# A change to a kernel

A Trainium2 kernel in raw Bass. Each change is traced through the code before it is run; then its result is given, and at the end why.

## The inputs

From the reference program:

~~~python
D_MODEL = 1024
BATCH = 1
SEQ = 256
DEPTH = 2
GRID_W = 64
CTX_LEN = 256
HEAD_DIM = 64
ATTN_SCALE = HEAD_DIM ** -0.5
CONV_A_CH = D_MODEL // 2
CONV_A_WIDTH = 31
CONV_B_CH = D_MODEL // 2
CONV_B_WIDTH = 3
CONV_SPLITS = [CONV_A_CH, 2 * CONV_A_CH, 2 * CONV_A_CH + CONV_B_CH, 2 * CONV_A_CH + 2 * CONV_B_CH]
CONV_IN_COLS = 2 * CONV_A_CH + 3 * CONV_B_CH
CONV_OUT_ROWS = CONV_A_CH + CONV_B_CH
GQA_Q_HEADS = (D_MODEL // 2) // HEAD_DIM
GQA_KV_HEADS = GQA_Q_HEADS // 4
NA_HEADS = (D_MODEL // 2) // HEAD_DIM
NA_WIN_ROWS = 8
NA_WIN_COLS = 16
Q_BLOCK = 128
ROPE_THETA = 10000.0
ROPE_AXIS_DIM = HEAD_DIM // 2
Q_COLS_C = GQA_Q_HEADS * HEAD_DIM
KV_COLS_C = GQA_KV_HEADS * HEAD_DIM
COLS_D = NA_HEADS * HEAD_DIM
ATTN_SPLITS = [Q_COLS_C, Q_COLS_C + KV_COLS_C, Q_COLS_C + 2 * KV_COLS_C,
               Q_COLS_C + 2 * KV_COLS_C + COLS_D, Q_COLS_C + 2 * KV_COLS_C + 2 * COLS_D]
ATTN_IN_COLS = Q_COLS_C + 2 * KV_COLS_C + 3 * COLS_D
N_GROUPS = 4
DEPTH_2 = 1
def setup_inputs(seed=0):
    out = dict(first_inputs(seed))
    for name, value in second_inputs(seed + 1).items():
        if name != "x":
            out[name + "_2"] = value
    return out
def setup_inputs(seed=0):
    import zlib
    import numpy as np
    out = dict(_drawn_inputs(seed))
    spreads = {}
    factors = {'ctx': 5.836,
     'ada_b': 4.859,
     'conv_a_dw_b': 8.0,
     'conv_a_ln_g': 8.0,
     'conv_a_ln_b': 8.0,
     'q_norm_g': 8.0,
     'k_norm_g': 8.0,
     'na_rel_bias': 8.0,
     'router_b1': 8.0,
     'router_b2': 8.0,
     'b_mod_2': 5.639,
     'norm1_g_2': 6.861,
     'ssm_a_re_2': 64.0,
     'ssm_a_im_2': 64.0,
     'ssm_log_dt_2': 64.0,
     'ssm_b_re_2': 64.0,
     'ssm_b_im_2': 64.0,
     'ssm_c_re_2': 64.0,
     'ssm_c_im_2': 64.0,
     'b_ssm_glu_2': 47.168,
     'kv_norm_g_2': 8.0,
     'idx_k_norm_g_2': 8.0,
     'norm2_g_2': 3.901}
    for name, (base, spread) in spreads.items():
        noise = np.random.default_rng([zlib.crc32(name.encode()), seed]).standard_normal(out[name].shape)
        drawn = base * np.exp(spread * noise) if base else spread * noise
        out[name] = jnp.asarray(drawn.astype(out[name].dtype))
    for name, factor in factors.items():
        out[name] = (out[name] * factor).astype(out[name].dtype)
    return out
~~~

## The kernel

This version passes the check below. Parts that the changes do not touch are left out, as marked.

~~~python
from contextlib import ExitStack
import numpy as np
import concourse.bass as bass
from concourse import mybir
# ... lines 5 to 10 stand in the diff
D = 1024
KD = D // P
SEQ = 256
TOK = 2 * SEQ
HD = 64
HEADS = 8
# ... lines 17 to 27 stand in the diff
LN_EPS = 1e-5
RMS_EPS = 1e-6
SCALE = HD ** -0.5
# ... lines 31 to 44 left out
    for name, width in widths.items():
# ... lines 46 to 48 left out
PARAM_AT, PARAM_W = places(PARAM)
CONST_AT, CONST_W = places(CONST)
class Count:
    def __init__(self, sem):
        self.sem, self.n = sem, 0
    def __call__(self, ins):
        self.n += 1
        return ins.then_inc(self.sem, 1)
def weight_chunks(w):
# ... lines 58 to 60 left out
    def cols(ap, edges):
        return [rows(ap, a, b) for a, b in zip(edges, edges[1:])]
    six = list(range(0, 6 * D + 1, 512))
    before = [rows_ for i in (0, 1) for rows_ in cols(w["ada_w"][i], six)] + cols(w["w_mod_2"][0], six)
    before += cols(w["conv_w_in"][0], range(0, 2561, 512)) + cols(w["conv_w_out"][0], [0, 512, 1024])
    middle = cols(w["attn_w_in"][0], [0, 512, 768, 1280, 1792, 2304]) + cols(w["attn_w_out"][0], [0, 512, 1024])
    after = cols(w["w_in_2"][0], [0, 512, 1024, 1476, 1988, 2500, 3012, 3524])
# ... lines 68 to 74 left out
def two_blocks(nc, w, out):
    before, middle, after = weight_chunks(w)
    per_moe = 3 * NE
    start = {"before": 0, "moe0": len(before), "middle": len(before) + per_moe}
    start["moe1"] = start["middle"] + len(middle)
# ... lines 80 to 86 stand in the diff
                sems[name] = ctx.enter_context(nc.semaphore(name))
            return sems[name]
        ring = sb("ring", RING * SLOT)
# ... lines 90 to 104 stand in the diff
            return t[:, off:off + a * b].rearrange("p (a b) -> p a b", a=a)
        def v4(t, off, a, b, c):
            return t[:, off:off + a * b * c].rearrange("p (a b c) -> p a b c", a=a, b=b)
        def pr(name, i=0, n=None):
            a, width = PARAM_AT[name]
            return par[:, a + i:a + (width if n is None else i + n)]
        def cn(name, i=0, n=None):
            a, width = CONST_AT[name]
            return con[:, a + i:a + (width if n is None else i + n)]
        X = v3(x_t, 0, KD, TOK)
        H = v3(h_t, 0, KD, TOK)
        ident = cn("ident")
        cond_s = v3(sm, 0, 8, 2)
        cond2_s = sm[:, 16:24]
        MOD = [v3(mods, 0, 48, 2), v3(mods, 96, 48, 2), v3(mods, 192, 48, 1)]
# ... lines 120 to 123 left out
        v_full, v_free, a_full, a_free = sem("v_full"), sem("v_free"), sem("a_full"), sem("a_free")
        slot_loaded = [sem(f"slot_loaded{i}") for i in range(RING)]
# ... lines 126 to 131 stand in the diff
        PW, QW = SEQ + 2 * PAD, SEQ + 2
# ... lines 133 to 148 stand in the diff
        prob = [b3[:, 1024 + 512 * i:1536 + 512 * i] for i in range(2)]
        prob_t = [v3(b3, 2048 + 512 * i, 4, P) for i in range(2)]
        bias = [v3(b3, 3072 + 512 * i, 2, SEQ) for i in range(2)]
        logit = [b3[:, 4096 + 512 * i:4608 + 512 * i] for i in range(2)]
# ... lines 153 to 159 stand in the diff
        sgb, misc = v3(b12, 4096, KD, SEQ), v3(b12, 6144, 2, 452)
        qi_t, ckv_t, ki_t = v3(b12, 7048, 2, SEQ), b12[:, 7560:7816], b12[:, 7816:8072]
# ... lines 162 to 184 left out
        def _(pe):
            lane = {"v": 0, "a": 0}
            def group(which, emit, b=None):
                n = lane[which]
                full, free, banks = (v_full, v_free, V_BANKS) if which == "v" else (a_full, a_free, A_BANKS)
                if n >= 4:
                    pe.wait_ge(free, n - 3)
                emit(banks[n % 4]).then_inc(full, 1)
                lane[which] = n + 1
            def taken():
                pe.wait_ge(v_free, lane["v"])
                if lane["a"]:
                    pe.wait_ge(a_free, lane["a"])
# ... lines 198 to 201 left out
            def mark(name):
                marks[name] = (lane["v"], lane["a"])
            def sum_k(o, lhs, rhs, nk):
# ... lines 205 to 220 stand in the diff
                for m in range(ncols // P):
                    group(lanes[m % len(lanes)],
                          lambda b: sum_k(b[:, 0:ntok], lambda k: wt[:, k, m * P:(m + 1) * P], rhs, nk))
                done_with(n)
            def token_out(n, which, lhs, tiles, ncols):
                loaded(n)
                wt = chunk(n, KD, ncols)
# ... lines 228 to 235 left out
            def transposes(b, pieces):
                for o, i in pieces:
                    last = pe.transpose(b[0:i.shape[-1], o:o + i.shape[0]], i, ident[0:i.shape[0], 0:i.shape[0]])
                return last
            def moe(layer, tiles):
                n0 = start[f"moe{layer}"]
                ntok = tiles * P
# ... lines 243 to 252 stand in the diff
                        last = sum_k(b[:, 36 * t:36 * t + 36], lambda k: H[:, k, t * P:(t + 1) * P],
# ... lines 254 to 259 stand in the diff
                        for s in range(min(t + 1, tiles)):
                            tri = cn("before") if s == t else ones_c[:, :]
                            last = pe.matmul(b[:, NE * t:NE * t + NE], tri, sel[:, s, :],
                                             start=(s == 0), stop=(s == min(t, tiles - 1)))
# ... lines 264 to 274 stand in the diff
                        cs = [n0 + 3 * j + i for i in range(3)]
# ... lines 276 to 328 stand in the diff
            for j, which in enumerate("vaaav"):
                channel_out(n + j, which, lambda k: H[:, k, :], KD, 512, TOK)
# ... lines 331 to 475 left out
            for c in range(6):
                loaded(n + 24 + c)
                ks = range(4 * c, min(4 * c + 4, KF))
                wt = chunk(n + 24 + c, len(ks), D)
                for kk, k in enumerate(ks):
                    for m in range(KD):
                        last = pe.matmul(bank[m][:, 0:SEQ], wt[:, kk, m * P:(m + 1) * P], f_hid[:, k, :],
                                         start=(k == 0), stop=(k == KF - 1))
                        if k == KF - 1:
                            last.then_inc(sem("down_full"), 1)
            pe.wait_ge(sem("rms3_sum0"), 1)
            pe.matmul(bank[0][:, 0:SEQ], ones_d[:, :], ln_s[0][:, 0:SEQ], start=True, stop=True).then_inc(sem("rms3_full"), 1)
# ... lines 488 to 494 left out
        def _(dv):
            step = Count(sem("dve_step"))
            taken = Count(v_free)
            def done():
# ... lines 499 to 502 left out
            def full():
                dv.wait_ge(v_full, taken.n + 1)
                return V_BANKS[taken.n % 4]
            def do(ins):
                step(ins)
                done()
            def tt(o, a, b, op):
# ... lines 510 to 519 stand in the diff
                    step(dv.tensor_scalar(m, m, 1.0, None, ALU.add))
                done()
            def modulate(i, part, event):
                for k in range(KD):
                    ins = dv.tensor_scalar(H[:, k, 0:SEQ], X[:, k, 0:SEQ], mod(i, part + 1, k, 0), mod(i, part, k, 0),
                                           ALU.mult, ALU.add)
                ins.then_inc(sem(event), 1)
# ... lines 527 to 529 left out
            def layer_norm(name, z, nk, ntok, sq, event):
                s = [x[:, 0:ntok] for x in ln_s]
                k_sum(s[0], z, ntok).then_inc(sem(f"{name}_sum0"), 1)
# ... lines 533 to 536 left out
                k_sum(s[0], sq, ntok).then_inc(sem(f"{name}_sum1"), 1)
                b = full()
                taken(dv.tensor_scalar(s[1], b[:, 0:ntok], LN_EPS, None, ALU.add))
                dv.wait_ge(sem(f"{name}_root"), 1)
                do(dv.reciprocal(s[1], s[2]))
# ... lines 542 to 550 stand in the diff
                done()
                l1, l2 = route[:, 0:tiles, 0:NG], route[:, 0:tiles, NG:36]
# ... lines 553 to 564 left out
                tt(four[1], l1, to4(g[0]), ALU.subtract).then_inc(sem(f"group_shift{layer}"), 1)
# ... lines 566 to 583 left out
                tt(g[4], g[3], g[2], ALU.subtract).then_inc(sem(f"pair_shift{layer}"), 1)
# ... lines 585 to 587 left out
                dv.wait_ge(sem(f"pair_exp{layer}"), 1)
                do(dv.tensor_scalar(g[6], g[5], 1.0, None, ALU.add))
# ... lines 590 to 595 stand in the diff
                do(tt(gt, gt, tm, ALU.add))
                b = full()
# ... lines 598 to 605 left out
                for c in range(1, ntok // CAP):
                    do(dv.tensor_scalar(nch[2], nch[0], float(c * CAP), None, ALU.is_gt))
                    do(tt(nch[1], nch[1], nch[2], ALU.add))
# ... lines 609 to 651 stand in the diff
                layer_norm(f"ln{i}", X[:, :, 0:ntok], KD, ntok, v3(b12, 4096, KD, TOK)[:, :, 0:ntok], f"x_hat{i}")
                dv.wait_ge(sem(f"x_normed{i}"), 1)
            dv.memset(ones_d[:, :], 1.0 / D).then_inc(sem("ones"), 1)
# ... lines 655 to 662 left out
            modulation(0, "ada_b0")
            modulation(1, "ada_b1")
# ... lines 665 to 678 stand in the diff
            done()
            for tap in range(TAPS):
                for m in range(4):
                    o = a_val[:, m, :].rearrange("p (s n) -> p s n", s=2)
                    src = ya_pad[:, m, :, tap:tap + SEQ]
                    wt = pr("dwa", m * TAPS + tap, 1)
                    if tap == 0:
                        step(dv.tensor_scalar(o, src, wt, pr("dw_b", m, 1), ALU.mult, ALU.add))
                    else:
                        dv.wait_ge(step.sem, step.n - 3)
# ... lines 689 to 695 stand in the diff
                    (taken if s_ else step)(ins)
            done()
            for tap in range(3):
                for m in range(4):
                    o = a_sig[:, m, :].rearrange("p (s n) -> p s n", s=2)
                    src = cb_pad[:, m, :, tap:tap + SEQ]
                    wt = pr("dwb", m * 3 + tap, 1)
# ... lines 703 to 710 left out
            dv.wait_ge(a_free, marks["y_conv"][1])
# ... lines 712 to 1055 left out
        def _(ac):
            taken = Count(a_free)
            def full():
                ac.wait_ge(a_full, taken.n + 1)
                return A_BANKS[taken.n % 4]
            def act(o, i, f, **kw):
                return ac.activation(o, i, f, **kw)
            def modulate(i, part, event):
                for k in range(KD):
                    ins = act(H[:, k, SEQ:TOK], X[:, k, SEQ:TOK], ACT.Identity, scale=mod(i, part + 1, k, 1),
                              bias=mod(i, part, k, 1))
                ins.then_inc(sem(event), 1)
            def root(name, ntok):
                if name == "rms3":
                    ac.wait_ge(sem("rms3_var"), 1)
                else:
                    ac.wait_ge(v_free, marks[name][0])
                act(ln_s[2][:, 0:ntok], ln_s[1][:, 0:ntok], ACT.Sqrt).then_inc(sem(f"{name}_root"), 1)
            def gain(i, j, ntok, g_name, b_name):
                root(f"ln{i}", ntok)
                ac.wait_ge(sem(f"x_hat{i}"), 1)
                for k in range(KD):
                    ins = act(X[:, k, 0:ntok], X[:, k, 0:ntok], ACT.Identity, scale=pr(g_name, 8 * j + k, 1),
                              bias=pr(b_name, 8 * j + k, 1))
                ins.then_inc(sem(f"x_normed{i}"), 1)
                ac.wait_ge(sem(f"x_normed{i}"), 1)
            def gated(i, part, ntok, o):
                for m in range(KD):
                    b = full()
                    for src in range(ntok // SEQ):
                        ins = act(o[:, m, src * SEQ:(src + 1) * SEQ], b[:, src * SEQ:(src + 1) * SEQ], ACT.Copy,
                                  scale=mod(i, part, m, src))
# ... lines 1088 to 1117 stand in the diff
                        ins = act(H[:, k, src * SEQ:(src + 1) * SEQ], acc[:, k, src * SEQ:(src + 1) * SEQ], ACT.Copy,
                                  scale=mod(layer, 5, k, src))
                ins.then_inc(sem(f"y_moe{layer}"), 1)
# ... lines 1121 to 1123 left out
            act(sm[:, 0:16], pr("cond"), ACT.Silu).then_inc(sem("cond_ready"), 1)
            act(cond2_s, pr("cond2"), ACT.Silu).then_inc(sem("cond_ready"), 1)
# ... lines 1126 to 1131 stand in the diff
            modulate(0, 0, "h_a0")
            for dst, f in ((a_sig, ACT.Sigmoid), (b_gate, ACT.Copy), (c_gate, ACT.Copy)):
                for m in range(4):
# ... lines 1135 to 1138 left out
            for m in range(4):
                ins = act(a_val[:, m, :], a_val[:, m, :], ACT.Silu, scale=pr("cln_g", m, 1), bias=pr("cln_b", m, 1))
            ins.then_inc(sem("conv_ya"), 1)
# ... lines 1142 to 1156 left out
            for i in range(6):
                nh = 8 if i < 2 else 2
                ac.wait_ge(sem("head_var"), i + 1)
                act(st[:, 16:16 + nh], st[:, 0:nh], ACT.Sqrt).then_inc(sem("head_root"), 1)
# ... lines 1161 to 1247 left out
            for m in range(KD):
                ac.wait_ge(sem("down_full"), m + 1)
                ins = act(U[:, m, :], bank[m][:, 0:SEQ], ACT.Copy, scale=mod(2, 5, m, 0))
            ins.then_inc(sem("y_ffn"), 1)
            root("rms3", SEQ)
            for t in range(2):
                ac.wait_ge(sem("final_full"), 2 * t + 2)
                act(fin[:, t, 512:1024], bank[2 + 2 * t][:, :], ACT.Copy).then_inc(sem("fin_a"), 1)
        @block.sync
        def _(sp):
            x_rows = w["x"][0].rearrange("(t p) d -> p t d", p=P)
            c_rows = w["ctx"][0].rearrange("(t p) d -> p t d", p=P)
            for t in range(2):
                sp.dma_start(tok_in[:, t, :], x_rows[:, t, :]).then_inc(sem("x_in"), 16)
                sp.dma_start(tok_in[:, 2 + t, :], c_rows[:, t, :]).then_inc(sem("x_in"), 16)
            def load(n, src):
                sp.dma_start(chunk(n, src.shape[1], src.shape[2]), src).then_inc(slot_loaded[n % RING], 16)
            def straight(name, chunks, skip=0):
                for j, src in enumerate(chunks):
                    n = start[name] + j
                    if j >= skip and n >= RING:
                        v, a = read_by[n - RING]
                        sp.wait_ge(v_full, v)
                        if a:
                            sp.wait_ge(a_full, a)
                    load(n, src)
            def experts(layer):
                n0 = start[f"moe{layer}"]
# ... lines 1276 to 1278 left out
                for j in range(6):
                    v, a = read_by[n0 + j - RING]
                    sp.wait_ge(v_full, v)
                    if a:
                        sp.wait_ge(a_full, a)
                    load(n0 + j, ws[j % 3][j // 3])
                sp.wait_ge(sem(f"table_ready{layer}"), 1)
# ... lines 1286 to 1298 stand in the diff
                for j in range(RING):
                    if j % 3 == 0:
                        sp.wait_ge(sem(f"y_full{layer}"), total[j // 3] * 2)
                    load(start[name] + j, chunks[j])
                straight_from(name, chunks, RING)
            def straight_from(name, chunks, first):
                for j in range(first, len(chunks)):
                    n = start[name] + j
                    v, a = read_by[n - RING]
                    sp.wait_ge(v_full, v)
                    if a:
                        sp.wait_ge(a_full, a)
# ... lines 1311 to 1315 left out
            sp.wait_ge(sem("fin_v"), 2)
            sp.wait_ge(sem("fin_a"), 2)
            sp.dma_start(o, fin).then_inc(sem("stored"), 16)
            sp.wait_ge(sem("stored"), 16)
# ... lines 1320 to 1322 left out
def packed_params(a):
    def cols(v):
# ... lines 1325 to 1334 left out
        cond=np.stack([cols(a["c"]), cols(a["c_ctx"])], 2).reshape(P, 16), cond2=cols(a["c_2"]),
# ... lines 1336 to 1349 left out
    for name, width in PARAM.items():
# ... lines 1351 to 1361 left out
    first = np.clip(qc - 8, 0, grid_w - 16)[:, None]
    parts = dict(
        ident=np.eye(P), before=p[:, None] < p[None, :], iota=np.broadcast_to(n, (P, SEQ)), cos=tab(np.cos), sin=tab(np.sin),
# ... lines 1365 to 1384 left out
~~~

## The check

Each version is built for the chip and then run in the instruction-level simulator with its race detector on. The run must end, and the outputs must be finite and agree with the reference within bounds. A version can fail by a data race, a semaphore race, a deadlock, NaN or inf, wrong values, a read of memory that it has not written, or a refusal by the build. The simulator fills memory that was never written with NaN and refuses most reads of bytes that still belong to an earlier tile.

## Change 1, to the kernel above

~~~diff
--- before.py
+++ after.py
@@ -5,6 +5,7 @@
 ALU = mybir.AluOpType
 ACT = mybir.ActivationFunctionType
 F32 = mybir.dt.float32
+F32R = mybir.dt.float32r
 I32 = mybir.dt.int32
 AX = mybir.AxisListType.X
 P = 128
@@ -17,11 +18,15 @@
 NE = 32
 NG = 4
 HID = 512
-CAP = 64
+CAP = 128
+MOST = NE + 2 * TOK // CAP
+CHUNKS = MOST + 8
 RING = 6
 SLOT = 4096
 FFN = 2816
 KF = FFN // P
+B3 = 4992 + 1024
+PART_BANKS = (6, 7, 0, 1, 4, 5, 6, 7)
 TAPS = 31
 PAD = TAPS // 2
 ALPHA = float((2 * 2) ** 0.25)
@@ -80,7 +85,12 @@
     start["after"] = start["moe1"] + per_moe
     with ExitStack() as ctx:
         def sb(name, width, dt=F32):
-            return ctx.enter_context(nc.sbuf_tensor(name, [P, width], dt))
+            where[name] = nc.sbuf_base + sum(widths.values()) * 4
+            widths[name] = -(-width // 8) * 8
+            return nc.alloc_sbuf_tensor_at(name, [P, width], dt, offset=where[name])
+        def rounded(name, of, first, width):
+            return nc.alloc_sbuf_tensor_at(name, [P, width], F32R, offset=where[of] + 4 * first)
+        where, widths = {}, {}
         sems = {}
         def sem(name):
             if name not in sems:
@@ -90,15 +100,16 @@
         x_t = sb("x_t", KD * TOK)
         h_t = sb("h_t", KD * TOK)
         b12 = sb("b12", 8192)
-        b3 = sb("b3", 5120)
+        b3 = sb("b3", B3)
         par = sb("par", PARAM_W)
         con = sb("con", CONST_W)
         ones_d = sb("ones_d", P)
         ones_c = sb("ones_c", P)
         ones_m = sb("ones_m", P)
         mods = sb("mods", 96 + 96 + 48)
-        sm = sb("sm", 640)
-        cum = ctx.enter_context(nc.sbuf_tensor("cum", [P, NE + 1], I32))
+        sm = sb("sm", 392)
+        owner = sb("owner", CHUNKS, I32)
+        cum = sb("cum", NE + 1 + 7, I32)
         bank = [ctx.enter_context(nc.psum_tensor(f"bank{i}", [P, 512], F32)) for i in range(8)]
         V_BANKS, A_BANKS = bank[:4], bank[4:]
         def v3(t, off, a, b):
@@ -126,6 +137,7 @@
         marks = {}
         read_by = {}
         tok_in = v3(b12, 0, 4, D)
+        mod_rows = b12[:, 0:6 * D]
         a_val, a_sig = v3(b12, 0, 4, TOK), v3(b12, 2048, 4, TOK)
         conv_y = v3(b12, 0, 8, TOK)
         b_gate, c_gate = v3(b12, 4096, 4, TOK), v3(b12, 6144, 4, TOK)
@@ -133,16 +145,19 @@
         ya_pad, cb_pad = v4(b3, 0, 4, 2, PW), v4(b3, 4 * 2 * PW, 4, 2, QW)
         ln_sq = b12[:, 4096:8192]
         ln_s = [b3[:, 4 * 2 * PW + 512 * i:4 * 2 * PW + 512 * (i + 1)] for i in range(3)]
-        h_tok, acc = v3(b12, 0, 4, D), v3(b12, 4096, KD, TOK)
-        disp, comb = v3(b3, 0, 4, CAP), v3(b3, 256, 4, CAP)
-        xe = v3(b3, 512, KD, CAP)
-        comb_t = b3[0:CAP, 1024:1536]
-        silu_g, hid = b3[:, 1536:1792], v3(b3, 1792, 4, CAP)
-        y_e = b3[0:CAP, 2048:3072]
-        route = v3(b3, 3072, 4, 36)
-        rank, gates, sel, one1, one2, tmp32, ml = [v3(b3, 3216 + 128 * i, 4, NE) for i in range(7)]
-        nch = [b3[:, 4112 + 32 * i:4144 + 32 * i] for i in range(3)]
-        small = b3[:, 4224:4352]
+        h_lo_full, acc = v3(b12, 4096, 4, D), H
+        h_hi, h_lo = v3(rounded("h_hi", "b12", 0, 4096), 0, 4, D), v3(rounded("h_lo", "b12", 4096, 4096), 0, 4, D)
+        disp, comb = v3(rounded("disp", "b3", 0, 512), 0, 4, CAP), v3(b3, 512, 4, CAP)
+        xe, comb_t = v3(b3, 1024, KD, CAP), rounded("comb_t", "b3", 2048, 512)[:, :]
+        silu_g, hid = b3[:, 2560:3072], v3(b3, 3072, 4, CAP)
+        xe_rows, y_hi = b3[:, 3584:4608], rounded("y_hi", "b3", 3584, 1024)[:, :]
+        y_lo = rounded("y_lo", "b3", 4992, 1024)[:, :]
+        h_hi_f, disp_f, y_hi_f = [t.bitcast(F32) for t in (h_hi, disp, y_hi)]
+        rank, gates, small = v3(b3, 4608, 4, NE), v3(b3, 4736, 4, NE), b3[:, 4864:4992]
+        place, slot_gate, per_chunk = small[:, 0:4], small[:, 4:5], small[:, 80:80 + CHUNKS]
+        route = v3(b3, 1024, 4, 36)
+        sel, one1, one2, tmp32, ml = [v3(b3, 1168 + 128 * i, 4, NE) for i in range(5)]
+        nch = [b3[:, 1808 + 32 * i:1840 + 32 * i] for i in range(3)]
         q_tok, kv_tok, kd_t = v3(b12, 0, 2, 512), v3(b12, 1024, 4, 256), v3(b12, 2048, 4, TOK)
         vd_tok, qd_t, qc_t = v3(b12, 4096, 4, 512), v3(b12, 6144, 4, SEQ), v3(b12, 7168, 4, SEQ)
         kc_t = v3(b3, 0, 2, TOK)
@@ -153,7 +168,7 @@
         o_tok, o_t = v3(h_t, 0, 2, D), v3(h_t, 2048, KD, SEQ)
         y_gated = v3(b12, 4096, KD, SEQ)
         kdup = v4(b3, 4096, 4, 2, P)
-        st = sm[:, 64:640]
+        st = sm[:, 64:392]
         X2 = X[:, :, 0:SEQ]
         U = v3(h_t, 0, KD, SEQ)
         xs_t, q2_t, sga = v3(b12, 0, 4, SEQ), v3(b12, 1024, 4, SEQ), v3(b12, 2048, KD, SEQ)
@@ -205,16 +220,14 @@
                 for k in range(nk):
                     last = pe.matmul(o, lhs(k), rhs(k), start=(k == 0), stop=(k == nk - 1))
                 return last
-            def modulation(n0, which, cond, width):
+            def modulation(n0, cond, width):
                 for j in range(12):
                     loaded(n0 + j)
                     wt = chunk(n0 + j, KD, 512)
-                    def emit(b):
-                        for m in range(4):
-                            last = sum_k(b[:, m * width:(m + 1) * width], lambda k: wt[:, k, m * P:(m + 1) * P], cond, KD)
-                        return last
-                    group("v", emit)
+                    group("va"[j % 2], lambda b: sum_k(b[0:width, :], cond, lambda k: wt[:, k, :], KD))
                     done_with(n0 + j)
+                taken()
+                group("v", lambda b: transposes(b, [(width * m, mod_rows[0:width, m * P:(m + 1) * P]) for m in range(48)]))
             def channel_out(n, lanes, rhs, nk, ncols, ntok):
                 loaded(n)
                 wt = chunk(n, nk, ncols)
@@ -243,10 +256,6 @@
                 pe.wait_ge(sem(f"h2_v{layer}"), 1)
                 if layer == 0:
                     pe.wait_ge(sem(f"h2_a{layer}"), 1)
-                for t in range(tiles):
-                    for half in range(2):
-                        group("va"[half], lambda b: transposes(b, [
-                            (P * kk, H[:, 4 * half + kk, t * P:(t + 1) * P]) for kk in range(4)]))
                 def logits(b):
                     rw = v3(par, PARAM_AT["rw"][0] + 288 * layer, KD, 36)
                     for t in range(tiles):
@@ -254,6 +263,10 @@
                                      lambda k: rw[:, k, :], KD)
                     return last
                 group("v", logits)
+                for t in range(tiles):
+                    for half in range(2):
+                        group("a", lambda b: transposes(b, [
+                            (P * kk, H[:, 4 * half + kk, t * P:(t + 1) * P]) for kk in range(4)]))
                 pe.wait_ge(sem(f"chosen{layer}"), 1)
                 def ranks(b):
                     for t in range(tiles + 1):
@@ -264,11 +277,32 @@
                     return last
                 group("v", ranks)
                 taken()
-                s = {k: sem(f"{k}{layer}") for k in ("dispatch_ready", "combine_ready", "xe_full", "xe_taken", "gt_full",
-                                                      "gt_taken", "gate_full", "up_full", "gate_taken", "hid_ready",
-                                                      "y_full", "y_taken", "part_full", "part_added")}
+                s = {k: sem(f"{k}{layer}") for k in ("dispatch_ready", "combine_ready", "rows_full", "rows_taken",
+                                                      "xe_full", "xe_taken", "gt_full", "gt_taken", "gate_full",
+                                                      "up_full", "hid_ready", "y_full", "hi_ready", "lo_ready",
+                                                      "part_full", "part_added")}
+                pe.wait_ge(sem(f"h_split{layer}"), 1)
                 pe.wait_ge(sem(f"table_ready{layer}"), 1)
-                pe.sem_inc(s["xe_full"], 1)
+                pe.sem_inc(s["rows_full"], 2)
+                pe.sem_inc(s["gt_full"], 1)
+                def dispatch(n):
+                    pe.wait_ge(s["dispatch_ready"], n + 1)
+                    pe.wait_ge(s["xe_taken"], n + 1)
+                    for half in range(2):
+                        for part in (h_hi, h_lo):
+                            for t in range(tiles):
+                                last = pe.matmul(bank[half][:, :], disp[:, t, :],
+                                                 part[:, t, half * 512:(half + 1) * 512],
+                                                 start=(part is h_hi and t == 0), stop=(part is h_lo and t == tiles - 1))
+                        last.then_inc(s["rows_full"], 1)
+                def turn(n):
+                    pe.wait_ge(s["rows_taken"], n + 1)
+                    for half in range(2):
+                        last = transposes(bank[half], [(P * k, xe_rows[:, (4 * half + k) * P:(4 * half + k + 1) * P])
+                                                       for k in range(4)])
+                    last.then_inc(s["xe_full"], 1)
+                dispatch(0)
+                turn(0)
                 with pe.Fori(0, NE // 2) as pair:
                     for j in range(2):
                         e = pair * 2 + j
@@ -276,53 +310,58 @@
                         wg, wu, wd = chunk(cs[0], KD, HID), chunk(cs[1], KD, HID), chunk(cs[2], 4, D)
                         for c in cs:
                             pe.wait_ge(slot_loaded[c % RING], pair * 16 + 16 * (c // RING + 1))
-                        trips = pe.value_load(cum[0:1, bass.ds(e + 1, 1)], min_val=1, max_val=NE * 8)
-                        first = pe.value_load(cum[0:1, bass.ds(e, 1)], min_val=0, max_val=NE * 8)
+                        trips = pe.value_load(cum[0:1, bass.ds(e + 1, 1)], min_val=1, max_val=MOST)
+                        if j == 0:
+                            first = pe.value_load(cum[0:1, bass.ds(e, 1)], min_val=0, max_val=MOST)
+                        else:
+                            first = first_trips
+                        first_trips = trips
                         with pe.Fori(first, trips) as n:
-                            pe.wait_ge(s["dispatch_ready"], n + 1)
-                            pe.wait_ge(s["xe_taken"], n + 1)
-                            for k in range(KD):
-                                if k == KD - 1:
-                                    pe.wait_ge(s["combine_ready"], n + 1)
-                                    pe.wait_ge(s["gt_taken"], n + 1)
-                                for t in range(tiles):
-                                    last = pe.matmul(bank[0][:, k * CAP:(k + 1) * CAP], h_tok[:, t, k * P:(k + 1) * P],
-                                                     disp[:, t, :], start=(t == 0), stop=(t == tiles - 1))
-                            last.then_inc(s["xe_full"], 1)
-                            for t in range(tiles):
-                                last = pe.transpose(bank[1][0:CAP, t * P:(t + 1) * P], comb[:, t, :], ident)
-                            last.then_inc(s["gt_full"], 1)
                             pe.wait_ge(s["xe_taken"], n + 2)
                             pe.wait_ge(s["hid_ready"], n + 1)
-                            for wt, b, name in ((wg, bank[2], "gate_full"), (wu, bank[3], "up_full")):
+                            for wt, b, name in ((wg, bank[3], "gate_full"), (wu, bank[2], "up_full")):
                                 for m in range(4):
                                     for k in range(KD):
                                         last = pe.matmul(b[:, m * CAP:(m + 1) * CAP], wt[:, k, m * P:(m + 1) * P],
                                                          xe[:, k, :], start=(k == 0), stop=(k == KD - 1))
                                 last.then_inc(s[name], 1)
+                            pe.wait_ge(s["part_added"], n * KD + KD)
+                            dispatch(n + 1)
                             pe.wait_ge(s["hid_ready"], n + 2)
+                            pe.wait_ge(s["combine_ready"], n + 1)
+                            for t in range(tiles):
+                                last = pe.transpose(bank[3][:, t * P:(t + 1) * P], comb[:, t, :], ident)
+                            last.then_inc(s["gt_full"], 1)
                             for half in range(2):
-                                pe.wait_ge(s["y_taken"], n * 2 + half + 1)
                                 for k in range(4):
-                                    last = pe.matmul(bank[4 + half][0:CAP, :], hid[:, k, :],
+                                    last = pe.matmul(bank[4 + half][:, :], hid[:, k, :],
                                                      wd[:, k, half * 512:(half + 1) * 512], start=(k == 0), stop=(k == 3))
                                 last.then_inc(s["y_full"], 1)
-                            pe.wait_ge(s["gt_taken"], n + 2)
+                                if half == 0:
+                                    turn(n + 1)
+                            pe.wait_ge(s["gt_taken"], n + 1)
                             for k in range(KD):
                                 if k % 4 == 0:
-                                    pe.wait_ge(s["y_taken"], n * 2 + k // 4 + 3)
-                                pe.wait_ge(s["part_added"], n * KD + k + 1)
-                                pe.matmul(bank[6 + k % 2][:, 0:ntok], y_e[:, k * P:(k + 1) * P], comb_t[:, 0:ntok],
-                                          start=True, stop=True).then_inc(s["part_full"], 1)
+                                    pe.wait_ge(s["hi_ready"], n * 2 + k // 4 + 1)
+                                    pe.wait_ge(s["lo_ready"], n * 2 + k // 4 + 1)
+                                    if k == 0:
+                                        pe.wait_ge(s["xe_taken"], n + 2)
+                                if k >= 6:
+                                    pe.wait_ge(s["part_added"], n * KD + k + 3)
+                                b = bank[PART_BANKS[k]][:, 0:ntok]
+                                pe.matmul(b, y_hi[:, k * P:(k + 1) * P], comb_t[:, 0:ntok], start=True, stop=False)
+                                pe.matmul(b, y_lo[:, k * P:(k + 1) * P], comb_t[:, 0:ntok], start=False, stop=True) \
+                                    .then_inc(s["part_full"], 1)
             pe.wait_ge(sem("consts"), 16)
             pe.wait_ge(sem("x_in"), 64)
             pe.wait_ge(sem("ones"), 3)
             for k in range(KD):
                 group("va"[k % 2], lambda b: transposes(b, [(P * t, tok_in[:, t, k * P:(k + 1) * P]) for t in range(4)]))
             pe.wait_ge(sem("cond_ready"), 2)
-            modulation(0, 0, lambda k: cond_s[:, k, :], 2)
-            modulation(12, 1, lambda k: cond_s[:, k, :], 2)
-            modulation(24, 2, lambda k: cond2_s[:, k:k + 1], 1)
+            modulation(0, lambda k: cond_s[:, k, :], 2)
+            modulation(12, lambda k: cond_s[:, k, :], 2)
+            modulation(24, lambda k: cond2_s[:, k:k + 1], 1)
+            mark("mods")
             pe.wait_ge(sem("h_v0"), 1)
             pe.wait_ge(sem("h_a0"), 1)
             n = 36
@@ -510,10 +549,11 @@
                 return dv.tensor_tensor(o, a, b, op)
             def modulation(i, bias_name):
                 width = 2 if i < 2 else 1
-                for j in range(12):
+                for j in range(0, 12, 2):
                     b = full()
-                    taken(tt(MOD[i][:, 4 * j:4 * j + 4, :], v3(b, 0, 4, width),
-                             pr(bias_name, 4 * j, 4).unsqueeze(2).broadcast_to([P, 4, width]), ALU.add))
+                    taken(dv.tensor_copy(mod_rows[0:width, j * 512:(j + 1) * 512], b[0:width, :]))
+                b = full()
+                taken(tt(MOD[i], v3(b, 0, 48, width), pr(bias_name).unsqueeze(2).broadcast_to([P, 48, width]), ALU.add))
                 done()
                 for part in (1, 4):
                     m = MOD[i][:, 8 * part:8 * part + 8, :]
@@ -542,9 +582,6 @@
                 tt(z, z, s[1].unsqueeze(1).broadcast_to([P, nk, ntok]), ALU.mult).then_inc(sem(event), 1)
             def moe(layer, tiles):
                 ntok = tiles * P
-                for t in range(tiles):
-                    b = full()
-                    taken(dv.tensor_copy(h_tok[:, t, 0:512], b[:, :]))
                 b = full()
                 rb = pr("rb", 36 * layer, 36).unsqueeze(1).broadcast_to([P, tiles, 36])
                 taken(tt(route[:, 0:tiles, :], v3(b, 0, tiles, 36), rb, ALU.add))
@@ -590,6 +627,10 @@
                 do(tt(g[6], g[6], g[1], ALU.mult))
                 do(dv.reciprocal(fl(g[6]), fl(g[6])))
                 do(tt(g[5], g[5], g[6], ALU.mult))
+                dv.wait_ge(sem(f"h_copied{layer}"), 2 * tiles)
+                for t in range(tiles):
+                    ins = tt(h_lo[:, t, :], h_lo_full[:, t, :], h_hi_f[:, t, :], ALU.subtract)
+                ins.then_inc(sem(f"h_split{layer}"), 1)
                 gt = gates[:, 0:tiles, :]
                 do(tt(gt, o1, to32(g[6]), ALU.mult))
                 do(tt(tm, o2, to32(g[5]), ALU.mult))
@@ -609,43 +650,64 @@
                 do(dv.memset(nch[0], 1.0))
                 do(dv.tensor_tensor_scan(nch[2], nch[0], nch[1], 0.0, ALU.mult, ALU.add))
                 do(dv.memset(cum[:, 0:1], 0))
+                past = v3(h_t, 0, CHUNKS, NE)
+                do(tt(past, nch[2].unsqueeze(1).broadcast_to([P, CHUNKS, NE]),
+                      cn("iota", 0, CHUNKS).unsqueeze(2).broadcast_to([P, CHUNKS, NE]), ALU.is_le))
+                do(dv.tensor_reduce(per_chunk, past, AX, ALU.add))
+                do(dv.tensor_scalar(owner[:, :], per_chunk, NE - 1.0, None, ALU.min))
+                do(tt(past, past, nch[1].unsqueeze(1).broadcast_to([P, CHUNKS, NE]), ALU.mult))
+                do(dv.tensor_reduce(per_chunk, past, AX, ALU.add))
+                do(tt(per_chunk, cn("iota", 0, CHUNKS), per_chunk, ALU.subtract))
+                do(dv.tensor_scalar(per_chunk, per_chunk, float(CAP), None, ALU.mult))
                 do(dv.memset(acc[:, :, 0:ntok], 0.0))
                 dv.tensor_copy(cum[:, 1:NE + 1], nch[2]).then_inc(sem(f"table_ready{layer}"), 1)
                 dv.wait_ge(sem(f"table_ready{layer}"), 1)
-                s = {k: sem(f"{k}{layer}") for k in ("dispatch_ready", "combine_ready", "xe_full", "gt_full", "gt_taken",
-                                                      "gate_taken", "up_full", "hid_ready", "part_full", "part_added",
-                                                      "rank_moved")}
-                for name, n in (("gt_taken", 1), ("hid_ready", 1), ("part_added", 2), ("rank_moved", 1)):
-                    dv.sem_inc(s[name], n)
-                rank_e = rank[:, 0:tiles, :]
-                with dv.Fori(0, NE) as e:
-                    trips = dv.value_load(cum[0:1, bass.ds(e + 1, 1)], min_val=1, max_val=NE * 8)
-                    first = dv.value_load(cum[0:1, bass.ds(e, 1)], min_val=0, max_val=NE * 8)
-                    with dv.Fori(first, trips) as n:
-                        wide = lambda a: a.broadcast_to([P, tiles, CAP])
-                        dv.wait_ge(s["xe_full"], n + 1)
-                        dv.wait_ge(s["rank_moved"], n + 1)
-                        tt(disp[:, 0:tiles, :], cn("iota", 0, CAP).unsqueeze(1).broadcast_to([P, tiles, CAP]),
-                           wide(rank[:, 0:tiles, bass.ds(e, 1)]), ALU.is_equal).then_inc(s["dispatch_ready"], 1)
-                        dv.wait_ge(s["dispatch_ready"], n + 1)
-                        tt(comb[:, 0:tiles, :], disp[:, 0:tiles, :], wide(gates[:, 0:tiles, bass.ds(e, 1)]), ALU.mult) \
-                            .then_inc(s["combine_ready"], 1)
-                        re = rank[:, 0:tiles, bass.ds(e, 1)]
-                        dv.tensor_scalar(re, re, -float(CAP), None, ALU.add).then_inc(s["rank_moved"], 1)
-                        dv.wait_ge(s["gt_full"], n + 1)
-                        dv.tensor_copy(comb_t[:, 0:ntok], bank[1][0:CAP, 0:ntok]).then_inc(s["gt_taken"], 1)
-                        dv.wait_ge(s["gate_taken"], n + 1)
-                        dv.wait_ge(s["up_full"], n + 1)
-                        tt(hid.rearrange("p m s -> p (m s)"), silu_g, bank[3][:, 0:4 * CAP], ALU.mult) \
-                            .then_inc(s["hid_ready"], 1)
-                        for k in range(KD):
-                            dv.wait_ge(s["part_full"], n * KD + k + 1)
-                            dv.wait_ge(s["part_added"], n * KD + k + 1)
-                            tt(acc[:, k, 0:ntok], acc[:, k, 0:ntok], bank[6 + k % 2][:, 0:ntok], ALU.add) \
-                                .then_inc(s["part_added"], 1)
-                total = dv.value_load(cum[0:1, NE:NE + 1], min_val=1, max_val=NE * 8)
-                dv.wait_ge(s["part_added"], total * KD + 2)
-                dv.tensor_copy(nch[0], nch[1]).then_inc(sem(f"moe_done{layer}"), 1)
+                s = {k: sem(f"{k}{layer}") for k in ("rows_full", "placed", "dispatch_ready", "combine_ready", "gt_full",
+                                                      "gate_weights", "gt_taken", "gate_taken", "up_full", "hid_ready",
+                                                      "hi_ready", "lo_ready", "y_full", "part_full", "part_added")}
+                dv.sem_inc(s["hid_ready"], 1)
+                def place_tokens(n):
+                    e = dv.value_load(owner[0:1, bass.ds(n, 1)], min_val=0, max_val=NE - 1)
+                    dv.wait_ge(s["rows_full"], n * 2 + 2)
+                    dv.tensor_scalar(place[:, 0:tiles], rank[:, 0:tiles, bass.ds(e, 1)].rearrange("p t o -> p (t o)"),
+                                     per_chunk[:, bass.ds(n, 1)], None, ALU.subtract).then_inc(s["placed"], 1)
+                    dv.wait_ge(s["placed"], n + 1)
+                    tt(disp[:, 0:tiles, :], cn("iota", 0, CAP).unsqueeze(1).broadcast_to([P, tiles, CAP]),
+                       place[:, 0:tiles].unsqueeze(2).broadcast_to([P, tiles, CAP]), ALU.is_equal) \
+                        .then_inc(s["dispatch_ready"], 1)
+                    return e
+                def weigh_tokens(n, e):
+                    dv.wait_ge(s["dispatch_ready"], n + 1)
+                    dv.wait_ge(s["gt_full"], n + 1)
+                    tt(comb[:, 0:tiles, :], disp_f[:, 0:tiles, :],
+                       gates[:, 0:tiles, bass.ds(e, 1)].broadcast_to([P, tiles, CAP]), ALU.mult) \
+                        .then_inc(s["combine_ready"], 1)
+                weigh_tokens(0, place_tokens(0))
+                dv.sem_inc(s["part_added"], KD)
+                total = dv.value_load(cum[0:1, NE:NE + 1], min_val=1, max_val=MOST)
+                with dv.Fori(0, total) as n:
+                    e = place_tokens(n + 1)
+                    dv.wait_ge(s["gate_taken"], n + 1)
+                    dv.wait_ge(s["up_full"], n + 1)
+                    tt(hid.rearrange("p m s -> p (m s)"), silu_g, bank[2][:, :], ALU.mult).then_inc(s["hid_ready"], 1)
+                    dv.wait_ge(s["gt_full"], n + 2)
+                    dv.tensor_reduce(slot_gate, bank[3][:, 0:ntok], AX, ALU.add).then_inc(s["gate_weights"], 1)
+                    dv.tensor_scalar(comb_t[:, 0:ntok], bank[3][:, 0:ntok], 0.0, None, ALU.is_gt) \
+                        .then_inc(s["gt_taken"], 1)
+                    weigh_tokens(n + 1, e)
+                    dv.wait_ge(s["gate_weights"], n + 1)
+                    for half in range(2):
+                        dv.wait_ge(s["hi_ready"], n * 2 + half + 1)
+                        cols = slice(half * 512, (half + 1) * 512)
+                        dv.scalar_tensor_tensor(y_lo[:, cols], bank[4 + half][:, :], slot_gate, y_hi_f[:, cols],
+                                                ALU.mult, ALU.subtract).then_inc(s["lo_ready"], 1)
+                    for k in range(KD):
+                        dv.wait_ge(s["part_full"], n * KD + k + 1)
+                        dv.wait_ge(s["part_added"], n * KD + k + 1)
+                        tt(acc[:, k, 0:ntok], acc[:, k, 0:ntok], bank[PART_BANKS[k]][:, 0:ntok], ALU.add) \
+                            .then_inc(s["part_added"], 1)
+                dv.wait_ge(s["part_added"], total * KD + KD)
+                dv.tensor_copy(small[:, 0:1], acc[:, 0, 0:1]).then_inc(sem(f"moe_done{layer}"), 1)
             def residual(y, ntok):
                 do(dv.scalar_tensor_tensor(X[:, :, 0:ntok], X[:, :, 0:ntok], ALPHA, y[:, :, 0:ntok], ALU.mult, ALU.add))
             def block_norm(i, ntok):
@@ -665,14 +727,14 @@
             modulation(2, "b_mod")
             dv.tensor_copy(st[:, 0:1], mods[:, 0:1]).then_inc(sem("mods_ready"), 1)
             dv.wait_ge(sem("mods_ready"), 1)
-            dv.wait_ge(a_free, 4)
+            dv.wait_ge(a_free, marks["mods"][1])
             modulate(0, 0, "h_v0")
             for m in range(4):
                 b = full()
                 taken(dv.tensor_copy(a_val[:, m, :], b[:, :]))
             done()
             for m in range(4):
-                dv.wait_ge(a_free, 4 + m + 1)
+                dv.wait_ge(a_free, marks["mods"][1] + m + 1)
                 for s_ in range(2):
                     step(tt(ya_pad[:, m, s_, PAD:PAD + SEQ], a_val[:, m, s_ * SEQ:(s_ + 1) * SEQ],
                             a_sig[:, m, s_ * SEQ:(s_ + 1) * SEQ], ALU.mult))
@@ -689,7 +751,7 @@
                         step(dv.scalar_tensor_tensor(o, src, wt, o, ALU.mult, ALU.add))
             for m in range(4):
                 b = full()
-                dv.wait_ge(a_free, 4 + 8 + m + 1)
+                dv.wait_ge(a_free, marks["mods"][1] + 8 + m + 1)
                 for s_ in range(2):
                     ins = tt(cb_pad[:, m, s_, 1:1 + SEQ], b[:, s_ * SEQ:(s_ + 1) * SEQ],
                              c_gate[:, m, s_ * SEQ:(s_ + 1) * SEQ], ALU.mult)
@@ -1088,30 +1150,47 @@
                     taken(ins)
             def moe(layer, tiles):
                 ntok = tiles * P
-                for t in range(tiles):
-                    b = full()
-                    taken(act(h_tok[:, t, 512:1024], b[:, :], ACT.Copy))
+                copied = Count(sem(f"h_copied{layer}"))
+                def copy_h(i):
+                    b, t, cols = full(), i // 2, slice(i % 2 * 512, (i % 2 + 1) * 512)
+                    copied(act(h_hi[:, t, cols], b[:, :], ACT.Copy))
+                    taken(act(h_lo_full[:, t, cols], b[:, :], ACT.Copy))
+                for i in range(2 * tiles):
+                    copy_h(i)
                 g = [small[:, 4 * i:4 * i + tiles] for i in range(8)]
                 four = [v3(small, 32 + 16 * i, 4, NG)[:, 0:tiles, :] for i in range(3)]
                 ac.wait_ge(sem(f"group_shift{layer}"), 1)
                 act(four[2], four[1], ACT.Exp).then_inc(sem(f"group_exp{layer}"), 1)
                 ac.wait_ge(sem(f"pair_shift{layer}"), 1)
                 act(g[5], g[4], ACT.Exp).then_inc(sem(f"pair_exp{layer}"), 1)
-                s = {k: sem(f"{k}{layer}") for k in ("xe_full", "xe_taken", "gate_full", "gate_taken", "y_full", "y_taken",
-                                                      "hid_ready", "part_full")}
-                for name, n in (("xe_taken", 1), ("y_taken", 2)):
-                    ac.sem_inc(s[name], n)
+                s = {k: sem(f"{k}{layer}") for k in ("rows_full", "rows_taken", "xe_full", "xe_taken", "gate_full",
+                                                      "gate_taken", "gate_weights", "y_full", "hi_ready", "hid_ready")}
+                ac.sem_inc(s["xe_taken"], 1)
                 ac.wait_ge(sem(f"table_ready{layer}"), 1)
-                total = ac.value_load(cum[0:1, NE:NE + 1], min_val=1, max_val=NE * 8)
+                total = ac.value_load(cum[0:1, NE:NE + 1], min_val=1, max_val=MOST)
+                def take_rows(n):
+                    for half in range(2):
+                        ac.wait_ge(s["rows_full"], n * 2 + half + 3)
+                        ins = act(xe_rows[:, half * 512:(half + 1) * 512], bank[half][:, :], ACT.Copy)
+                    ins.then_inc(s["rows_taken"], 1)
+                def take_xe(n):
+                    ac.wait_ge(s["xe_full"], n + 1)
+                    for half in range(2):
+                        ins = act(xe[:, 4 * half:4 * half + 4, :].rearrange("p k s -> p (k s)"), bank[half][:, :], ACT.Copy)
+                    ins.then_inc(s["xe_taken"], 1)
+                take_rows(0)
+                take_xe(0)
                 with ac.Fori(0, total) as n:
-                    ac.wait_ge(s["xe_full"], n + 2)
-                    act(xe.rearrange("p k s -> p (k s)"), bank[0][:, :], ACT.Copy).then_inc(s["xe_taken"], 1)
                     ac.wait_ge(s["gate_full"], n + 1)
                     ac.wait_ge(s["hid_ready"], n + 1)
-                    act(silu_g, bank[2][:, 0:4 * CAP], ACT.Silu).then_inc(s["gate_taken"], 1)
+                    act(silu_g, bank[3][:, :], ACT.Silu).then_inc(s["gate_taken"], 1)
+                    take_rows(n + 1)
+                    take_xe(n + 1)
+                    ac.wait_ge(s["gate_weights"], n + 1)
                     for half in range(2):
                         ac.wait_ge(s["y_full"], n * 2 + half + 1)
-                        act(y_e[:, half * 512:(half + 1) * 512], bank[4 + half][0:CAP, :], ACT.Copy).then_inc(s["y_taken"], 1)
+                        act(y_hi[:, half * 512:(half + 1) * 512], bank[4 + half][:, :], ACT.Copy, scale=slot_gate) \
+                            .then_inc(s["hi_ready"], 1)
                 ac.wait_ge(sem(f"moe_done{layer}"), 1)
                 for k in range(KD):
                     for src in range(ntok // SEQ):
@@ -1126,6 +1205,10 @@
             for k in range(1, KD, 2):
                 b = full()
                 taken(act(X[:, k, :], b[:, :], ACT.Copy))
+            for width in (2, 2, 1):
+                for j in range(1, 12, 2):
+                    b = full()
+                    taken(act(mod_rows[0:width, j * 512:(j + 1) * 512], b[0:width, :], ACT.Copy))
             ac.wait_ge(sem("mods_ready"), 1)
             ac.wait_ge(v_free, 4)
             ac.wait_ge(a_free, taken.n)
@@ -1286,13 +1369,13 @@
                 y_full = sem(f"y_full{layer}")
                 with sp.Fori(1, NE // 2) as pair:
                     for j in range(2):
-                        done = sp.value_load(cum[0:1, bass.ds(pair * 2 + (j - 1), 1)], min_val=1, max_val=NE * 8)
+                        done = sp.value_load(cum[0:1, bass.ds(pair * 2 + (j - 1), 1)], min_val=1, max_val=MOST)
                         sp.wait_ge(y_full, done * 2)
                         for i in range(3):
                             c = n0 + 3 * j + i
                             src = ws[i][bass.ds(pair * 2 + j, 1)].rearrange("e p k n -> (e p) k n")
                             sp.dma_start(chunk(c, src.shape[1], src.shape[2]), src).then_inc(slot_loaded[c % RING], 16)
-                total = [sp.value_load(cum[0:1, i:i + 1], min_val=1, max_val=NE * 8) for i in (NE - 1, NE)]
+                total = [sp.value_load(cum[0:1, i:i + 1], min_val=1, max_val=MOST) for i in (NE - 1, NE)]
                 return total
             def after_experts(layer, name, chunks):
                 total = experts(layer)
~~~

### Trace

1. Hunks in order.
 - Constants: CAP 64→128, MOST = 32+1024/128 = 40, CHUNKS = 48, B3 = 6016, PART_BANKS.
 - Allocation at explicit offsets; F32R aliases over b12 and b3. sm shrinks to 392; owner is new; cum gets 40 columns.
 - acc becomes H, b3 gets a new map, st shrinks to 328 columns.
 - Modulation computes rows into mod_rows, then transposes; the groups split over lanes v and a.
 - MoE on PE: H transposes all on lane a; new dispatch/turn; gate in bank 3, up in bank 2, gates transposed into bank 3, parts in banks 6,7,0,1,4,5,6,7.
 - DVE: h_lo, owner, per_chunk, one loop over chunks. ACT: h_hi/h_lo_full copies, take_rows/take_xe, y_hi. SP: bounds only.

2. Space. Known bytes: ring 98304, x_t and h_t 32768, b12 32768, b3 24064, ones 1536, mods 960, sm 1568, owner 192, cum 160, together 192320. par and con are in omitted lines, so no total forms. The net growth is about 3 KB. Each width is rounded up to 8 elements, and the next base is the sum of earlier widths, so distinct names do not overlap.

3. Map of b3: disp 0–512, comb –1024, xe –2048, comb_t –2560, silu_g –3072, hid –3584, xe_rows/y_hi –4608, rank –4736, gates –4864, small –4992, y_lo –6016. Routing temporaries (1024–1904) lie under xe. Does xe destroy them early? The first xe write is take_xe(0), behind ACT's wait on table_ready, and that increment is on the DVE copy of nch[2] into cum. Afterwards only rank, gates, small and owner are read. per_chunk is small 80..127, beyond `four` (32..79).

4. Modulation. The output [width,512] comes from cond [128,width] as lhsT and wt [128,512]: legal, one bank. Even j goes to v, odd to a: six each, then one v transpose group. DVE takes 6+1, ACT 6 per modulation, so the counts match. PE's `taken()` waits for both lanes before reading mod_rows. For m=47, width 2, columns 94..95 are written, matching `v3(b,0,48,2)`. Overwriting mod_rows in modulation 1 needs a full event from a PE group issued after the transposes. tok_in underneath was read by earlier PE transposes. ACT has taken 4+18 = 22 when marks["mods"] is set; DVE's waits 22, 22+m+1 and 22+8+m+1 follow. ACT waits mods_ready before a_sig covers mod_rows.

5. H split. copied increments on the h_hi copy, while h_lo_full is copied one instruction later. With tiles=4, `dv.wait_ge(sem(f"h_copied{layer}"), 2 * tiles)` reaches 8 before the last h_lo_full write is done. Is DVE's read of h_lo_full a race? DVE has already passed `dv.wait_ge(sem(f"pair_exp{layer}"), 1)`, incremented by an ACT exp after all copies. The Trainium skill's PSUM page states ScalarE's queue is strict FIFO, so that later exp completing covers the copy. The h_split increment on the last subtraction gates PE. No cycle: PE transposes precede its wait on chosen, and ACT copies precede its wait on group_shift.

6. acc = H. past covers h_t 0..1535, and the memset then covers acc. H's readers on PE (logits, transposes) precede ranks, whose v_full DVE waited on. The final ACT scaling writes H from acc at identical elements. moe_done copies acc to small after part_added reaches total*8+8.

7. past is cum[e+1] ≤ n; its sum is the owner. At n = total it is 32, clamped to 31 by the min. The second reduction gives chunks before the owner, so per_chunk = local index × 128, replacing the decrement by CAP. Each extra chunk needs 128 assignments, so total ≤ 40 and index 40 < 48. For ntok 512, c runs 1..3, enough for four chunks. Every step uses `do`, so value_load of owner sees completed data.

8. Start. PE adds 2 to rows_full and 1 to gt_full. DVE place(0) needs 2, weigh(0) needs 1. dispatch(0) needs dispatch_ready 1 and xe_taken 1; rows_full becomes 4. ACT waits 3 and 4, rows_taken 1; turn(0) gives xe_full 1; take_xe gives xe_taken 2.

9. Trip n=0. PE needs xe_taken 2, hid_ready 1: gate→3, up→2. part_added 8 was preset. DVE place(1) needs rows_full 4, giving dispatch_ready 2; dispatch(1) brings rows_full to 6. ACT silu gives gate_taken 1, DVE hid_ready 2, PE combine_ready 1, gt_full 2. take_rows(1) waits 5, 6; turn(1) sits after y half 0 and needs rows_taken 2, already possible. take_xe(1) gives xe_taken 3; gate_weights 1 releases y_hi. No cycle. For n=20 the same arithmetic gives rows_full 44 before place(21) and 46 after dispatch(21). On the last trip dispatch(total) uses clamped owner data and is consumed by ACT's take_rows(total).

10. Banks 0,1: turn(n+1) output is read by take_xe(n+1), but PE before parts waits only `xe_taken, n + 2`, which take_xe(n) meets. Do parts k=2,3 overwrite unread data? PE also waits hi_ready 2n+1, whose ACT instruction follows take_xe(n+1) in the FIFO. That closes it. The next dispatch waits part_added 8n+16, so parts are read.
 Banks 4,5: DVE waits hi_ready before its read, separating ACT and DVE; k=4 waits both counts at 2n+2. Next y comes after part_added.
 Banks 6,7: k=6 waits 8n+9, exactly the add of k=0; k=7 waits 8n+10.
 Bank 3: silu is read before hid_ready n+2, then transposes; gt_taken n+1 is waited before the next gate. Bank 2: hid_ready n+1.

11. xe_rows and y_hi share bytes. y_hi(n) is written after xe_full n+2, so the transposes have read xe_rows. take_rows(n+2) needs dispatch(n+2), after parts(n) on PE. y_lo is done before the part through lo_ready. comb is rewritten only after gt_full n+2, disp after rows_full 2n+4, comb_t and hid after part_full of trip n−1. slot_gate is rewritten after the previous hi_ready waits.

12. Accumulating acc[k]: the previous add's count is 8+8(n−1)+k+1 = 8n+k+1, DVE's exact wait. The SP ring waits y_full at 2·cum; 2 increments per chunk remain, the second after wd's last read.

13. Values and legality. A slot column of comb has at most one token, so the row sum is its gate and is_gt gives the mask; hi+lo keeps precision. Both matmul operands are F32R, each written under its F32R name; comb transposes and gate/up stay F32. DVE and ACT operands have at most one PSUM tensor input. The rearrange merging a one-wide dim and the dynamic pointer scalar depend on the builder; nothing printed refuses them. Uses of st beyond column 328 would be in omitted lines.

14. No fault survives. The riskiest new access is parts k=2,3 into banks 0,1, closed by the wait on hi_ready before k=0; next is the late h_lo_full copy, closed by pair_exp. The forecast is a pass, with remaining risk in unseen space and builder rules.

Verdict before the run: it passes the check (chance of passing: 78 in 100).

### Result

The version was refused by the build.

~~~text
AssertionError: SBUF tensor ring_49 offset=16481 not aligned to 32
  line 1465, in kernel: two_blocks(nc, w, out)
  line 99, in two_blocks: ring = sb("ring", RING * SLOT)
  line 90, in sb: return nc.alloc_sbuf_tensor_at(name, [P, width], dt, offset=where[name])
~~~

## Trying a fix

The message says that `ring` was given offset 16481, which is not a multiple of 32. `ring` is the first tensor of `sb`, so `sum(widths.values()) * 4` is 0 and the offset is `nc.sbuf_base` alone: 16481 = 32 * 515 + 1. The change set this off by replacing `nc.sbuf_tensor`, which chose the address, with an explicit offset. Widths rounded to 8 elements of 4 bytes step by 32 bytes, so they carry the remainder of 1 on to every later tensor and to the `rounded` views, whose first columns 0, 2048, 3584, 4096 and 4992 are all multiples of 8. The repair has to align the start, here to 16512. Doing so once, before the first allocation, mends all of these places.

~~~diff
--- before.py
+++ after.py
@@ -86,5 +86,5 @@
     with ExitStack() as ctx:
         def sb(name, width, dt=F32):
-            where[name] = nc.sbuf_base + sum(widths.values()) * 4
+            where[name] = sbuf_start + sum(widths.values()) * 4
             widths[name] = -(-width // 8) * 8
             return nc.alloc_sbuf_tensor_at(name, [P, width], dt, offset=where[name])
@@ -92,4 +92,5 @@
             return nc.alloc_sbuf_tensor_at(name, [P, width], F32R, offset=where[of] + 4 * first)
         where, widths = {}, {}
+        sbuf_start = -(-nc.sbuf_base // 32) * 32
         sems = {}
         def sem(name):
~~~

The start becomes 16512, and every width and view offset adds a multiple of 32 bytes, so the alignment refusal should go. The cost is 31 bytes. The printed tensors take 192320 bytes, which leaves 20544 of 229376 for `par` and `con`, likely enough. The build stopped at the first allocation, so the aliased float32r views, the dynamic slices and the new semaphore order are still untested. They are the main risk. Chance of passing: 72 in 100.

The patched version passed the check.

The run confirms that rounding the start up once, in `sbuf_start`, meets the placement rule for `ring`, the later tensors and the aliased views; the patched version was not run on a chip. The patch cures the fault and gives up 31 bytes, with every part of the change kept. The forecast's "likely enough" room for `par` and `con` rested on left-out lines; the build bears it out.

## Why change 1 failed

The rule is the build's own: a tensor placed at an explicit offset with a call like those here must start at a multiple of 32, so the whole sum that gives that offset, the base included, has to come to a multiple of 32. Before the change, `nc.sbuf_tensor(name, [P, width], dt)` named no offset, and the kernel did not compute the start address of any tensor. The refusal came before any instruction of `two_blocks` was built.

On a chip. The build refuses this version, so no program exists and nothing reaches a chip.

The trace in hindsight. Step 2 went wrong. It said "Each width is rounded up to 8 elements, and the next base is the sum of earlier widths, so distinct names do not overlap". That left `nc.sbuf_base` out of the sum, tested overlap only, and took the start address as sound. The printed line adds the base unrounded, while only the widths are rounded. The base's value is not printed in the code, but nothing printed made it a multiple of 32, or even of the 4-byte element size that the Trainium skill's SBUF page requires.

Step 2 also says that the growth is about 3 KB. The printed widths give b3 +3584, sm −992, owner +192 and cum +28 (132 to 160), so +2812 bytes, which agrees.

Step 3 says that after `table_ready` "only rank, gates, small and owner are read". `cum` is read then too, by `value_load`, but it lies outside `b3`, so the step's answer about `xe` stands.

Step 13 tested operands for legality but not the new allocation call, and step 14 named builder rules only in general. Its sentence "No fault survives" was false, since the misaligned first allocation was still there. The synchronisation steps named no second fault, and the pass of the patched version agrees with that.

To carry over. When a change replaces the allocator's own placement by computed offsets, check that each resulting offset has the required alignment, with the starting base counted in: here, rounding the widths alone leaves all tensors as misaligned as the first.
